# Two-layer encoder: rotary attention, dilated biased attention, and convolutional gated feed-forward

A Trainium2 kernel in Tile, and a series of changes to it. Each change is traced through the code, then its result is given.

The kernel keeps 256 token rows in `h` and runs rotary attention, a feed-forward block, dilated attention with a relative bias, and a second feed-forward block. `feed` loads a weight block into `raw` on the sync queue, ScalarE and VectorE split it into `wh` and `wl`, and TensorE accumulates three products per tile in PSUM banks of tag `acc`. Work that follows a projection is written as generators in the list `pending`: `start` runs one to its first yield, and each half of a `feed` without `by_m` calls `step`, which advances only `pending[0]` and, when that ends, the next one as well. Tile derives its dependences from the order in which the code emits instructions, and a tile takes its slot at its first write. `project2` feeds all but the last `late` blocks of two outputs, calls `drain()`, and only then feeds the rest.

## The inputs

The reference program's inputs, by name, type and shape:

~~~text
x: float32 [1, 256, 2048]
a_w_qkv: float32 [1, 2048, 3072]
a_w_o: float32 [1, 2048, 2048]
a_q_gain: float32 [1, 128]
a_k_gain: float32 [1, 128]
b_w_qkv: float32 [1, 2048, 9216]
b_w_o: float32 [1, 3072, 2048]
rel_bias: float32 [32, 24]
mix_norm: float32 [2, 2048]
ffn_norm: float32 [2, 2048]
w_up: float32 [2, 2048, 11264]
conv_w: float32 [2, 3, 11264]
conv_b: float32 [2, 11264]
w_down: float32 [2, 5632, 2048]
final_norm: float32 [2048]
~~~

## The kernel

This version passes the check below.

~~~python
from contextlib import ExitStack
import concourse.bass as bass
import concourse.tile as tile
from concourse import mybir
from concourse._compat import with_exitstack
F32 = mybir.dt.float32
F32R = mybir.dt.float32r
AF = mybir.ActivationFunctionType
ALU = mybir.AluOpType
AX = mybir.AxisListType
P = 128
D = 2048
NT = 256
NKT = D // P
EPS = 1e-6
NPAIR = 11
HALVES = ((0, 6), (6, 11))
SCALE = 128.0 ** -0.5
NRAW, NHL = 3, 3
AHEAD = 30
NWARM = 11
@with_exitstack
def tile_encoder(ctx: ExitStack, tc: tile.TileContext, x, xT, w_a, w_ao, q_gain, k_gain, w_b, w_bo,
                 rel_bias, gains, w_up, conv, w_down, final_norm, rope, ident_c, onehot, out):
    nc = tc.nc
    PS = bass.MemoryType.PSUM
    cpool = ctx.enter_context(tc.tile_pool(name="cpool", bufs=1))
    hpool = ctx.enter_context(tc.tile_pool(name="hpool", bufs=1))
    spool = ctx.enter_context(tc.tile_pool(name="spool", bufs=1))
    small = ctx.enter_context(tc.tile_pool(name="small", bufs=2))
    accp = ctx.enter_context(tc.tile_pool(name="accp", bufs=4, space=PS))
    psp = ctx.enter_context(tc.tile_pool(name="psp", bufs=4, space=PS))
    dpool = ctx.enter_context(tc.tile_pool(name="dpool", bufs=1, space=bass.MemoryType.DRAM))
    ident = cpool.tile([P, P], F32, name="ident")
    gain = cpool.tile([P, 4, NKT], F32, name="gain")
    nc.scalar.dma_start(gain, gains)
    nc.gpsimd.dma_start(ident, ident_c)
    h = hpool.tile([P, 2, D], F32, name="h")
    nhalf = cpool.tile([P, 8], F32, name="nhalf")
    nc.gpsimd.memset(nhalf, -0.5)
    uid = [0]
    def nm(s):
        uid[0] += 1
        return f"{s}_{uid[0]}"
    def ps_tile():
        return psp.tile([P, 512], F32, tag="ps", name=nm("ps"))
    turn = [0]
    def copy(o, i):
        turn[0] ^= 1
        if turn[0]:
            nc.scalar.activation(o, i, AF.Copy)
        else:
            nc.vector.tensor_copy(o, i)
    pending = []
    def start(gen):
        if next(gen, StopIteration) is not StopIteration:
            pending.append(gen)
    def step():
        while pending:
            if next(pending[0], StopIteration) is not StopIteration:
                return
            pending.pop(0)
    def drain():
        while pending:
            step()
    def feed(accs, lhs, wap, first, last, by_m=False, pieces=1):
        raw = spool.tile([P, 4, 512], F32, tag="raw", name=nm("raw"), bufs=NRAW)
        rawf, w = raw.rearrange("p a c -> p (a c)"), 2048 // pieces
        for i in range(pieces):
            nc.sync.dma_start(rawf[:, i * w:(i + 1) * w], wap[:, i * w:(i + 1) * w])
        def mms(order):
            for m, kt in order:
                (wh, wl), j = hls[kt // 2], kt % 2
                xh, xl = lhs[kt]
                st, sp = first and kt == 0, last and kt == 3
                c = slice(m * P, (m + 1) * P)
                nc.tensor.matmul(accs[m], xh[:, c], wh[:, j, :], start=st, stop=False)
                nc.tensor.matmul(accs[m], xh[:, c], wl[:, j, :], start=False, stop=False)
                nc.tensor.matmul(accs[m], xl[:, c], wh[:, j, :], start=False, stop=sp)
        hls = []
        for s in range(2):
            wh = spool.tile([P, 2, 512], F32R, tag="wh", name=nm("wh"), bufs=NHL)
            wl = spool.tile([P, 2, 512], F32R, tag="wl", name=nm("wl"), bufs=NHL)
            r = raw[:, 2 * s:2 * s + 2, :]
            with tc.high_priority(offset=AHEAD):
                nc.scalar.activation(wh, r, AF.Copy)
                nc.vector.tensor_tensor(wl, r, wh.bitcast(F32), ALU.subtract)
            hls.append((wh, wl))
            if not by_m:
                mms([(m, kt) for kt in (2 * s, 2 * s + 1) for m in range(2)])
                step()
        if by_m:
            mms([(m, kt) for m in range(2) for kt in range(4)])
    def new_acc():
        return [accp.tile([P, 512], F32, tag="acc", name=nm("acc")) for _ in range(2)]
    def project(w, n, lhs, kgs, by_m=False):
        accs = new_acc()
        for i, kg in enumerate(kgs):
            end = i == len(kgs) - 1
            feed(accs, [lhs[4 * kg + j] for j in range(4)], w[n, kg], i == 0, end, by_m and end)
        return accs
    def project2(w, n0, n1, lhs, kgs, late, first_done, hook=None):
        a0, a1 = new_acc(), new_acc()
        early = len(kgs) - late
        for k, part in enumerate((range(early), range(early, len(kgs)))):
            if k == 1:
                drain()
            for accs, n in ((a0, n0), (a1, n1)):
                for i in part:
                    kg = kgs[i]
                    if hook is not None:
                        hook(n == n0, kg)
                    feed(accs, [lhs[4 * kg + j] for j in range(4)], w[n, kg], i == 0, i == len(kgs) - 1,
                         pieces=2 if hook is not None and i == 0 and n == n0 else 1)
                if k == 1 and n == n0:
                    first_done(a0)
        return a1
    def split(hi, lo, src):
        if lo is None:
            copy(hi, src)
            return
        nc.scalar.activation(hi, src, AF.Copy)
        nc.vector.tensor_tensor(lo, src, hi.bitcast(F32), ALU.subtract)
    def split_scaled(hi, lo, src, sc):
        nc.scalar.activation(hi, src, AF.Copy, scale=sc)
        if lo is None:
            return
        nc.vector.scalar_tensor_tensor(lo, src, sc, hi.bitcast(F32), ALU.mult, ALU.subtract)
    def mm3(o, lhsT, rhs, ls, rs, start, stop):
        (lh, ll), (rh, rl) = lhsT, rhs
        if ll is None:
            nc.tensor.matmul(o, lh[ls], rh[rs], start=start, stop=stop)
            return
        nc.tensor.matmul(o, lh[ls], rh[rs], start=start, stop=False)
        nc.tensor.matmul(o, lh[ls], rl[rs], start=False, stop=False)
        nc.tensor.matmul(o, ll[ls], rh[rs], start=False, stop=stop)
    def pair_tile(pool, shape, tag, bufs=1, whole=False):
        if whole:
            return pool.tile(shape, F32, tag=tag + "h", name=nm(tag), bufs=bufs), None
        return tuple(pool.tile(shape, F32R, tag=tag + c, name=nm(tag + c), bufs=bufs) for c in "hl")
    def new_slot(kt):
        return (hpool.tile([P, NT], F32R, tag=f"ah{kt}", name=nm("ah")),
                hpool.tile([P, NT], F32R, tag=f"al{kt}", name=nm("al")))
    def new_slots(kts):
        return {kt: new_slot(kt) for kt in kts}
    def sumsq_cols(ss, n, junk):
        for m in range(2):
            nc.scalar.activation(junk(), h[:, m, n * 512:(n + 1) * 512], AF.Square,
                                 accum_out=ss[:, m, n:n + 1])
    def transpose_cols(hT, n, g):
        for kp in range(2):
            if kp:
                yield
            t = ps_tile()
            for j in range(2):
                kt = 4 * n + 2 * kp + j
                for m in range(2):
                    nc.tensor.transpose(t[:, j * NT + m * P:j * NT + (m + 1) * P],
                                        h[:, m, kt * P:(kt + 1) * P], ident)
            for j in range(2):
                kt = 4 * n + 2 * kp + j
                hi = hpool.tile([P, NT], F32R, tag=f"xh{kt}", name=nm("xh"))
                lo = hpool.tile([P, NT], F32R, tag=f"xl{kt}", name=nm("xl"))
                split_scaled(hi, lo, t[:, j * NT:(j + 1) * NT], gain[:, g, kt:kt + 1])
                hT[kt] = (hi, lo)
    def late_transpose(hT, n, g):
        for _ in range(2):
            yield
        yield from transpose_cols(hT, n, g)
    def rsqrt_mean(dst, ss, n):
        w = ss.shape[-1]
        ms = small.tile([P, w], F32, tag="ms", name=nm("ms"))
        nc.vector.tensor_scalar(ms, ss, 1.0 / n, EPS, op0=ALU.mult, op1=ALU.add)
        nc.gpsimd.tensor_tensor(dst, ms, nhalf[:, :w], ALU.pow)
    warm = spool.tile([P, 2, 512], F32R, tag="wl", name="warm", bufs=NHL)
    nc.vector.memset(warm[:, 0, :].bitcast(F32), 0.0)
    wps = ps_tile()
    for _ in range(NWARM):
        nc.tensor.matmul(wps, warm[:, 0, :P], warm[:, 0, :], start=True, stop=True)
    def finish_rstd(ss):
        tot = small.tile([P, 2], F32, tag="tot", name=nm("tot"))
        nc.vector.tensor_reduce(tot, ss, axis=AX.X, op=ALU.add)
        rstd = small.tile([P, 2], F32, tag="rstd", name=nm("rstd"))
        rsqrt_mean(rstd, tot, D)
        return rstd
    def add_residual(accs, n):
        for m in range(2):
            hs = h[:, m, n * 512:(n + 1) * 512]
            nc.vector.tensor_tensor(hs, accs[m], hs, ALU.add)
    def new_ss():
        return small.tile([P, 2, 4], F32, tag="ss", name=nm("ss"))
    def junk_of(pool):
        return lambda: pool.tile([P, 512], F32, tag="junk", name=nm("junk"))
    def ffn(l, hT, ss_in, g_next, last, side=None):
        with tc.tile_pool(name=nm("fpool"), bufs=1) as fp:
            junk = junk_of(fp)
            shifted = fp.tile([P, 2, 512], F32, name=nm("shifted"))
            nc.gpsimd.memset(shifted, 0.0)
            rstd = finish_rstd(ss_in)
            part = small.tile([P, 2], F32, tag="part", name=nm("part"), bufs=1)
            hTn, ss = {}, new_ss()
            if last:
                fin = fp.tile([P, D], F32, name="fin")
                nc.gpsimd.dma_start(fin, final_norm.partition_broadcast(P))
            blocks = [b for p in range(NPAIR) for b in (p, NPAIR + p)]
            rows, taps = [], []
            def load_row():
                if blocks:
                    rows.append(fp.tile([1, 4 * 512], F32, tag="row", name=nm("row")))
                    nc.gpsimd.dma_start(rows[0], conv[l, blocks.pop(0)])
            def load_taps():
                if rows:
                    taps.append(fp.tile([P, 4, 512], F32, tag="taps", name=nm("taps")))
                    nc.gpsimd.partition_broadcast(taps[0].rearrange("p a c -> p (a c)"), rows.pop())
                    load_row()
            load_row()
            load_taps()
            def up_post(accs, cg=None, after=None):
                u = fp.tile([P, 2, 512], F32, tag="u", name=nm("u"), bufs=2)
                for m in range(2):
                    nc.scalar.activation(u[:, m, :], accs[m], AF.Copy, scale=rstd[:, m:m + 1])
                yield
                nc.sync.dma_start(shifted[1:P, 0, :], u[0:P - 1, 1, :])
                nc.sync.dma_start(shifted[0:P - 1, 1, :], u[1:P, 0, :])
                w = taps.pop()
                cv = cg if cg is not None else fp.tile([P, 2, 512], F32, tag="cv", name=nm("cv"))
                b = fp.tile([P, 2, 512], F32, tag="b", name=nm("b"))
                c = fp.tile([P, 2, 512], F32, tag="c", name=nm("c"))
                nc.gpsimd.tensor_tensor(b, u, w[:, 0:2, :], ALU.mult)
                nc.gpsimd.tensor_tensor(b, b, w[:, 3:4, :].to_broadcast([P, 2, 512]), ALU.add)
                nc.vector.tensor_tensor(cv, u, w[:, 2:3, :].to_broadcast([P, 2, 512]), ALU.mult)
                yield
                yield
                nc.vector.tensor_tensor(c, shifted, w[:, 0:2, :], ALU.mult)
                load_taps()
                nc.vector.tensor_tensor(cv, cv, c, ALU.add)
                yield
                for m in range(2):
                    nc.vector.tensor_tensor(cv[:, m, :], cv[:, m, :], b[:, 1 - m, :], ALU.add)
                if cg is not None:
                    nc.scalar.activation(cv, cv, AF.Silu)
                if after is not None:
                    yield from after(cv)
            def glu(cg, cv, slots, k0):
                yield
                nc.vector.tensor_tensor(cg, cg, cv, ALU.mult)
                yield
                for cp in range(2):
                    yield
                    t = ps_tile()
                    for j in range(2):
                        for m in range(2):
                            c = 2 * cp + j
                            nc.tensor.transpose(t[:, j * NT + m * P:j * NT + (m + 1) * P],
                                                cg[:, m, c * P:(c + 1) * P], ident)
                    for j in range(2):
                        split(*slots[k0 + 2 * cp + j], t[:, j * NT:(j + 1) * NT])
            kgs = list(range(4))
            for hf, (p0, p1) in enumerate(HALVES):
                slots = {}
                for p in range(p0, p1):
                    slots.update(new_slots(range(4 * (p - p0), 4 * (p - p0) + 4)))
                    cg = fp.tile([P, 2, 512], F32, tag="cg", name=nm("cg"), bufs=2)
                    def after(cv, cg=cg, slots=slots, k0=4 * (p - p0)):
                        return glu(cg, cv, slots, k0)
                    if p == 0:
                        va = project2(w_up[l], p, NPAIR + p, hT, kgs, 1,
                                      lambda a, cg=cg: start(up_post(a, cg)))
                    else:
                        ga = project(w_up[l], p, hT, kgs)
                        start(up_post(ga, cg))
                        va = project(w_up[l], NPAIR + p, hT, kgs)
                    start(up_post(va, None, after))
                    if p == 1 and side is not None:
                        start(side())
                def done(accs, n):
                    if hf == 1 and last:
                        for m in range(2):
                            cols = slice(n * 512, (n + 1) * 512)
                            hs = h[:, m, cols]
                            nc.vector.tensor_tensor(hs, accs[m], hs, ALU.add)
                            if n < 3:
                                nc.scalar.activation(junk(), hs, AF.Square, accum_out=ss[:, m, n:n + 1])
                                nc.gpsimd.tensor_tensor(hs, hs, fin[:, cols], ALU.mult)
                            else:
                                nc.vector.scalar_tensor_tensor(junk(), hs, 1.0, hs, ALU.mult, ALU.mult,
                                                               accum_out=ss[:, m, n:n + 1])
                                finish(m)
                        if n == 2:
                            nc.vector.tensor_reduce(part, ss[:, :, :3], axis=AX.X, op=ALU.add)
                            nc.vector.tensor_scalar(part, part, 1.0 / D, EPS, op0=ALU.mult, op1=ALU.add)
                        return
                    add_residual(accs, n)
                    if hf == 1:
                        sumsq_cols(ss, n, junk)
                        start(late_transpose(hTn, n, g_next))
                def finish(m):
                    ms = small.tile([P, 1], F32, tag="ms", name=nm("ms"))
                    nc.vector.tensor_scalar(ms, ss[:, m, 3:4], 1.0 / D, part[:, m:m + 1],
                                            op0=ALU.mult, op1=ALU.add)
                    r = small.tile([P, 1], F32, tag="rstd", name=nm("rstd"))
                    nc.gpsimd.tensor_tensor(r, ms, nhalf[:, :1], ALU.pow)
                    for n in (3, 0, 1, 2):
                        hs = h[:, m, n * 512:(n + 1) * 512]
                        if n == 3:
                            nc.vector.scalar_tensor_tensor(hs, hs, r, fin[:, n * 512:(n + 1) * 512],
                                                           ALU.mult, ALU.mult)
                        elif n == 0 or m == 0:
                            nc.scalar.activation(hs, hs, AF.Copy, scale=r)
                        else:
                            nc.vector.tensor_scalar(hs, hs, r, None, op0=ALU.mult)
                        eng = nc.scalar if m == 1 and n % 2 == 0 else nc.sync
                        eng.dma_start(out.rearrange("(p m) c -> m p c", m=2)[m, :, n * 512:(n + 1) * 512], hs)
                np_ = p1 - p0
                wd = w_down[l][:, p0:p1]
                done(project2(wd, 0, 1, slots, list(range(np_)), 1, lambda a: done(a, 0)), 1)
                for n in (2, 3):
                    done(project(wd, n, slots, list(range(np_)), last and hf == 1 and n == 3), n)
        return hTn, ss
    def out_proj(w, slots, kgs, late, g_next, junk):
        hTn, ss = {}, new_ss()
        def done(accs, n):
            add_residual(accs, n)
            sumsq_cols(ss, n, junk)
            start(late_transpose(hTn, n, g_next))
        done(project2(w, 0, 1, slots, kgs, late, lambda a: done(a, 0)), 1)
        for n in (2, 3):
            done(project(w, n, slots, kgs), n)
        return hTn, ss
    def evac_scaled(pool, accs, rstd, bufs=2):
        o = pool.tile([P, 2, 512], F32, tag="stg", name=nm("stg"), bufs=bufs)
        for m in range(2):
            nc.scalar.activation(o[:, m, :], accs[m], AF.Copy, scale=rstd[:, m:m + 1])
        return o
    def evac_split(pool, accs, rstd, whole=False):
        hi, lo = pair_tile(pool, [P, 2, 512], "v", 1, whole)
        for m in range(2):
            split_scaled(hi[:, m, :], lo if lo is None else lo[:, m, :], accs[m], rstd[:, m:m + 1])
        return hi, lo
    def heads_T(o, s):
        for hp in range(2):
            if hp:
                yield
            t = ps_tile()
            for j in range(2):
                for m in range(2):
                    i = 2 * hp + j
                    nc.tensor.transpose(t[:, j * NT + m * P:j * NT + (m + 1) * P],
                                        s[:, m, i * P:(i + 1) * P], ident)
            hi, lo = (v if v is None else v[:, 2 * hp:2 * hp + 2, :].rearrange("p a c -> p (a c)") for v in o)
            split(hi, lo, t)
    def mixer_a():
        with tc.tile_pool(name="apool", bufs=1) as ap:
            junk = junk_of(ap)
            hT, ss_in = {}, new_ss()
            kgs = list(range(4))
            rp = ap.tile([P, 2, 2, P], F32, name="rp")
            gbs = [ap.tile([P, P], F32, name=f"gb{i}") for i in range(2)]
            tabs = {}
            rstd = []
            def tables():
                nc.sync.dma_start(rp, rope)
                for (nme, g), gb in zip((("k", k_gain), ("q", q_gain)), gbs):
                    nc.sync.dma_start(gb, g.partition_broadcast(P))
                    ct = ap.tile([P, 2, P], F32, name="ct_" + nme)
                    st = ap.tile([P, 2, P], F32, name="st_" + nme)
                    gv = gb.rearrange("p (f e c) -> p f e c", f=2, e=2)
                    for m in range(2):
                        nc.gpsimd.tensor_tensor(ct[:, m, :], rp[:, 0, m, :], gb, ALU.mult)
                        so = st[:, m, :].rearrange("p (f e c) -> p f e c", f=2, e=2)
                        si = rp[:, 1, m, :].rearrange("p (f e c) -> p f e c", f=2, e=2)
                        for e in range(2):
                            nc.gpsimd.tensor_tensor(so[:, :, e, :], si[:, :, e, :], gv[:, :, 1 - e, :], ALU.mult)
                    tabs[nme] = (ct, st)
            def load_xT(n):
                xt = ap.tile([P, 4, NT], F32, tag=("qTh", "qTl", "vh", "vl")[n], name=nm("xt"))
                nc.sync.dma_start(xt, xT[:, 4 * n:4 * n + 4, :])
                for j in range(4):
                    kt = 4 * n + j
                    hT[kt] = (hpool.tile([P, NT], F32R, tag=f"xh{kt}", name=nm("xh")),
                              hpool.tile([P, NT], F32R, tag=f"xl{kt}", name=nm("xl")))
                    split_scaled(*hT[kt], xt[:, j, :], gain[:, 0, kt:kt + 1])
            def load_x(n):
                nc.sync.dma_start(h[:, :, n * 512:(n + 1) * 512],
                                  x[:, n * 512:(n + 1) * 512].rearrange("(p m) c -> p m c", m=2))
                sumsq_cols(ss_in, n, junk)
            def hook(first_block, kg):
                if first_block and kg < 3:
                    load_xT(kg)
                elif first_block:
                    load_x(2)
                    load_x(3)
                    rstd.append(finish_rstd(ss_in))
                elif kg == 0:
                    load_xT(3)
                elif kg == 1:
                    load_x(0)
                    tables()
                elif kg == 2:
                    load_x(1)
            def qk_post(accs, which):
                s = evac_scaled(ap, accs, rstd[0], 1)
                ct, st = tabs[which]
                ssq = small.tile([P, 8], F32, tag="ssq", name=nm("ssq"))
                r = small.tile([P, 8], F32, tag="rqk", name=nm("rqk"), bufs=3)
                ro = ap.tile([P, 2, 512], F32, tag="ro", name=nm("ro"))
                t2 = ap.tile([P, 2, 512], F32, tag="t2", name=nm("t2"))
                sq = ap.tile([P, 2, 512], F32, tag="sq", name=nm("sq"))
                for m in range(2):
                    nc.scalar.activation(sq[:, m, :], accs[m], AF.Square, scale=rstd[0][:, m:m + 1])
                rv, sv = (t.rearrange("p m (a c) -> p m a c", a=4) for t in (ro, s))
                nc.vector.tensor_tensor(rv, sv, ct[:, :, None, :].to_broadcast([P, 2, 4, P]), ALU.mult)
                for m in range(2):
                    t5, s5 = (t[:, m, :].rearrange("p (a f e c) -> p a f e c", a=4, f=2, e=2) for t in (t2, s))
                    st5 = st[:, m, :].rearrange("p (f e c) -> p f e c", f=2, e=2)
                    for e in range(2):
                        nc.gpsimd.tensor_tensor(t5[:, :, :, e, :], s5[:, :, :, 1 - e, :],
                                                st5[:, None, :, e, :].to_broadcast([P, 4, 2, 32]), ALU.mult)
                nc.vector.tensor_tensor(ro, ro, t2, ALU.add)
                nc.vector.tensor_reduce(ssq, sq.rearrange("p m (a c) -> p (m a) c", a=4), axis=AX.X, op=ALU.add)
                rsqrt_mean(r, ssq, P)
                return ro, r
            slots = new_slots(range(16))
            kT = pair_tile(ap, [P, 4, NT], "kT")
            def k_gen(accs):
                ro, rk = qk_post(accs, "k")
                for m in range(2):
                    kv = ro[:, m, :].rearrange("p (a c) -> p a c", a=4)
                    nc.vector.tensor_tensor(kv, kv, rk[:, 4 * m:4 * m + 4, None].to_broadcast([P, 4, P]),
                                            ALU.mult)
                yield
                yield
                yield from heads_T(kT, ro)
            va = project2(w_a, 4, 5, hT, kgs, 1, lambda a: start(k_gen(a)), hook)
            v = evac_split(ap, va, rstd[0])
            def attend(g, accs):
                ro, rq = qk_post(accs, "q")
                nc.vector.tensor_scalar(rq, rq, SCALE, None, op0=ALU.mult)
                rqv = rq.rearrange("p (m a) -> p m a", m=2)
                qT = pair_tile(ap, [P, 4, NT], "qT")
                yield
                yield
                yield
                for _ in heads_T(qT, ro):
                    pass
                prs, pTs, ots = {}, {}, {}
                for k in range(6):
                    yield
                    if k < 4:
                        i = k
                        s = ps_tile()
                        for m in range(2):
                            mm3(s[:, m * NT:(m + 1) * NT], qT, kT,
                                (slice(None), i, slice(m * P, (m + 1) * P)), (slice(None), g), True, True)
                        mx = small.tile([P, 2], F32, tag="mx", name=nm("mx"), bufs=3)
                        nc.vector.tensor_reduce(mx, s.rearrange("p (m c) -> p m c", m=2), axis=AX.X,
                                                op=ALU.max, negate=True)
                        nc.vector.tensor_tensor(mx, mx, rqv[:, :, i], ALU.mult)
                        pr = ap.tile([P, 2, NT], F32, tag="pr", name=nm("pr"), bufs=2)
                        l = small.tile([P, 2], F32, tag="l", name=nm("l"), bufs=3)
                        for m in range(2):
                            nc.scalar.activation(pr[:, m, :], s[:, m * NT:(m + 1) * NT], AF.Exp,
                                                 bias=mx[:, m:m + 1], scale=rq[:, 4 * m + i:4 * m + i + 1],
                                                 accum_out=l[:, m:m + 1])
                        nc.vector.reciprocal(l, l)
                        for m in range(2):
                            nc.vector.tensor_scalar(pr[:, m, :], pr[:, m, :], l[:, m:m + 1], None, op0=ALU.mult)
                        prs[i] = pr
                    if 1 <= k < 5:
                        i = k - 1
                        pr = prs.pop(i)
                        t = ps_tile()
                        for m in range(2):
                            for kt in range(2):
                                nc.tensor.transpose(t[:, kt * NT + m * P:kt * NT + (m + 1) * P],
                                                    pr[:, m, kt * P:(kt + 1) * P], ident)
                        pTs[i] = pair_tile(ap, [P, 2 * NT], "pT", 2)
                        split(pTs[i][0], pTs[i][1], t)
                    if k >= 2:
                        i = k - 2
                        pT = pTs.pop(i)
                        if i % 2 == 0:
                            ot = ps_tile()
                        j = i % 2
                        for kt in range(2):
                            mm3(ot[:, j * NT:(j + 1) * NT], v, pT,
                                (slice(None), kt, slice(g * P, (g + 1) * P)),
                                (slice(None), slice(kt * NT, (kt + 1) * NT)), kt == 0, kt == 1)
                        hi, lo = slots[4 * g + i]
                        split(hi, lo, ot[:, j * NT:(j + 1) * NT])
            for g in range(4):
                start(attend(g, project(w_a, g, hT, kgs)))
            return out_proj(w_ao, slots, kgs, 1, 1, junk)
    scr0 = dpool.tile([8, P, 512], F32, name="scr0")
    scr1 = dpool.tile([16, P, 256], F32, name="scr1")
    def bias_lines():
        with tc.tile_pool(name="lpool", bufs=1) as lp:
            oh = lp.tile([P, 1024], F32, name="oh")
            nc.gpsimd.dma_start(oh, onehot)
            rb = lp.tile([P, 24], F32, name="rb")
            nc.gpsimd.memset(rb, 0.0)
            nc.gpsimd.memset(rb[32:33, :], -1e30)
            nc.gpsimd.dma_start(rb[:32, :], rel_bias)
            lh = lp.tile([P, 24, 32], F32, name="lh")
            nc.vector.tensor_copy(lh, rb[:, :, None].to_broadcast([P, 24, 32]))
            for b in range(6):
                for _ in range(4):
                    yield
                c0, w = ((0, 512), (512, 256), (768, 256))[b // 2]
                t = ps_tile()
                nc.tensor.matmul(t[:, :w], lh[:, 4 * b:4 * b + 4, :].rearrange("p a r -> p (a r)"),
                                 oh[:, c0:c0 + w], start=True, stop=True)
                ln = lp.tile([P, 512], F32, tag="ln", name=nm("ln"), bufs=2)
                nc.vector.tensor_copy(ln[:, :w], t[:, :w])
                dst = scr0[4 * b:4 * b + 4] if b < 2 else scr1[4 * (b - 2):4 * (b - 2) + 4]
                for i in range(4):
                    nc.gpsimd.dma_start(dst[:, 32 * i:32 * i + 32, :], ln[:, :w])
    def mixer_b(hT, ss_in):
        with tc.tile_pool(name="bpool", bufs=1) as bp:
            junk = junk_of(bp)
            rstd = finish_rstd(ss_in)
            slots = {}
            kgs = list(range(4))
            bt0 = bp.tile([P, 4, 2, NT], F32, name="bt0")
            btg = [bp.tile([P, 4, P], F32, name=f"btg{g}") for g in range(2)]
            def biases(hf, g):
                if g == 0:
                    for m in range(2):
                        for b in range(2):
                            rho, sig = divmod(255 + b - m, 2)
                            src = bass.AP(tensor=scr0.tensor,
                                          offset=scr0.offset + 4 * hf * P * 512 + sig * 256 + rho,
                                          ap=[[511, P], [P * 512, 4], [1, P]])
                            nc.gpsimd.dma_start(bt0[:, :, m, b * P:(b + 1) * P], src)
                    return [bt0[:, i] for i in range(4)]
                bt = btg[g - 1]
                src = bass.AP(tensor=scr1.tensor,
                              offset=scr1.offset + ((g - 1) * 8 + 4 * hf) * P * 256 + 127,
                              ap=[[255, P], [P * 256, 4], [1, P]])
                nc.gpsimd.dma_start(bt, src)
                return [bt[:, i] for i in range(4)]
            allp = slice(None)
            for hf in range(2):
                nmx = small.tile([P, 3, 8], F32, tag="nmx", name=nm("nmx"))
                lsum = small.tile([P, 3, 8], F32, tag="lsum", name=nm("lsum"))
                nmv = nmx.rearrange("p g (m a) -> p g m a", m=2)
                probs = []
                e = small.tile([P, 3, 8], F32, tag="e", name=nm("e"))
                def k_gen(accs, kT):
                    ks = evac_scaled(bp, accs, rstd)
                    yield
                    yield
                    yield from heads_T(kT, ks)
                def s_gen(g, accs, kT, bts, nmx=nmx, lsum=lsum, nmv=nmv, probs=probs, e=e):
                    qs = evac_scaled(bp, accs, rstd)
                    qT = pair_tile(bp, [P, 4, NT], "qT", 1, g > 0)
                    yield
                    yield
                    yield from heads_T(qT, qs)
                    W = NT if g == 0 else P
                    for i in range(4):
                        yield
                        s = ps_tile()
                        for m in range(2):
                            ks_ = (allp, i) if g == 0 else (allp, i, slice(m * P, (m + 1) * P))
                            mm3(s[:, m * W:(m + 1) * W], qT, kT, (allp, i, slice(m * P, (m + 1) * P)), ks_,
                                True, True)
                        lg = bp.tile([P, 2, NT], F32, tag="lg", name=nm("lg"), bufs=2)
                        lgv = lg[:, :, :W]
                        b = bts[i] if g == 0 else bts[i][:, None, :].to_broadcast([P, 2, P])
                        nc.vector.scalar_tensor_tensor(lgv, s[:, :2 * W].rearrange("p (m c) -> p m c", m=2),
                                                       SCALE, b, ALU.mult, ALU.add)
                        nc.vector.tensor_reduce(nmv[:, g, :, i], lgv, axis=AX.X, op=ALU.max, negate=True)
                        sl = (2 * g + 1) * 4 + i
                        if g == 0:
                            pr = [hpool.tile([P, NT], F32, tag=f"a{c}{sl}", name=nm("pr")) for c in "hl"]
                        else:
                            pt = hpool.tile([P, NT], F32, tag=f"ah{sl}", name=nm("pr"))
                            pr = [pt[:, :P], pt[:, P:]]
                        for m in range(2):
                            c = 4 * m + i
                            nc.scalar.activation(pr[m], lg[:, m, :W], AF.Exp, bias=nmx[:, g, c:c + 1],
                                                 accum_out=lsum[:, g, c:c + 1])
                        probs.append(pr)
                    if g < 2:
                        return
                    mn = small.tile([P, 8], F32, tag="mn", name=nm("mn"))
                    nc.vector.tensor_tensor(mn, nmx[:, 0, :], nmx[:, 1, :], ALU.min)
                    nc.vector.tensor_tensor(mn, mn, nmx[:, 2, :], ALU.min)
                    nc.vector.tensor_tensor(e, mn[:, None, :].to_broadcast([P, 3, 8]), nmx, ALU.subtract)
                    nc.scalar.activation(e, e, AF.Exp)
                    nc.vector.tensor_tensor(lsum, lsum, e, ALU.mult)
                    nc.vector.tensor_tensor(mn, lsum[:, 0, :], lsum[:, 1, :], ALU.add)
                    nc.vector.tensor_tensor(mn, mn, lsum[:, 2, :], ALU.add)
                    nc.vector.reciprocal(mn, mn)
                    nc.vector.tensor_tensor(e, e, mn[:, None, :].to_broadcast([P, 3, 8]), ALU.mult)
                def v_gen(g, accs, hf=hf, probs=probs, e=e):
                    v = evac_split(bp, accs, rstd, g > 0)
                    pTs = {}
                    yield
                    for k in range(5):
                        yield
                        if k < 4:
                            i = k
                            pr = probs[4 * g + i]
                            t = ps_tile()
                            for m in range(2):
                                c = 4 * m + i
                                nc.vector.tensor_scalar(pr[m], pr[m], e[:, g, c:c + 1], None, op0=ALU.mult)
                                for kt in range(2 if g == 0 else 1):
                                    nc.tensor.transpose(t[:, kt * NT + m * P:kt * NT + (m + 1) * P],
                                                        pr[m][:, kt * P:(kt + 1) * P], ident)
                            pT = pTs[i] = pair_tile(bp, [P, 2 * NT], "pT", 2, g > 0)
                            n = 2 * NT if g == 0 else NT
                            split(pT[0][:, :n], pT[1] if pT[1] is None else pT[1][:, :n], t[:, :n])
                        if k >= 1:
                            i = k - 1
                            j = i % 2
                            pT = pTs.pop(i)
                            if j == 0:
                                o = ps_tile()
                            for kt in range(2):
                                vs = (allp, kt, slice(i * P, (i + 1) * P))
                                if g == 0:
                                    mm3(o[:, j * NT:(j + 1) * NT], v, pT, vs,
                                        (allp, slice(kt * NT, (kt + 1) * NT)), kt == 0, kt == 1)
                                else:
                                    mm3(o[:, j * NT + kt * P:j * NT + (kt + 1) * P], v, pT, vs,
                                        (allp, slice(kt * P, (kt + 1) * P)), True, True)
                            sl = (2 * g + hf) * 4 + i
                            slots[sl] = new_slot(sl)
                            hi, lo = slots[sl]
                            split(hi, lo, o[:, j * NT:(j + 1) * NT])
                for g in range(3):
                    bts = biases(hf, g)
                    ka = project(w_b, 6 * g + 2 + hf, hT, kgs)
                    kT = pair_tile(bp, [P, 4, NT], "kT", 1, g > 0)
                    start(k_gen(ka, kT))
                    start(s_gen(g, project(w_b, 6 * g + hf, hT, kgs), kT, bts))
                for g in range(3):
                    start(v_gen(g, project(w_b, 6 * g + 4 + hf, hT, kgs)))
            return out_proj(w_bo, slots, [0, 2, 4, 1, 3, 5], 3, 3, junk)
    hT, ss = mixer_a()
    hT, ss = ffn(0, hT, ss, 2, False, bias_lines)
    hT, ss = mixer_b(hT, ss)
    ffn(1, hT, ss, None, True)
def _bucket(rel):
    import numpy as np
    nb, exact = 16, 8
    n = np.abs(rel)
    nf = np.maximum(n, 1).astype(np.float32)
    big = exact + (np.log(nf / np.float32(exact)) / np.float32(np.log(1024 / exact))
                   * np.float32(nb - exact)).astype(np.int32)
    big = np.minimum(big, nb - 1)
    return np.where(rel > 0, nb, 0) + np.where(n < exact, n, big)
def _constants():
    import numpy as np
    t = np.arange(NT)
    inv = (np.float32(10000.0) ** (-np.arange(32, dtype=np.float32) / np.float32(32))).astype(np.float32)
    rope = np.zeros((P, 2, 2, P), np.float32)
    for half, pos in ((0, t // 64), (1, t % 64)):
        ang = pos.astype(np.float32)[:, None] * inv[None, :]
        c, s = np.cos(ang), np.sin(ang)
        b = 64 * half
        for tab, q1, q2 in ((0, c, c), (1, -s, s)):
            rope[:, tab, :, b:b + 64] = np.concatenate([q1, q2], axis=1).reshape(P, 2, 64)
    oh = np.zeros((P, 1024), np.float32)
    pos = np.arange(512)
    rel = pos - 255
    row = np.where(np.abs(rel) <= 64, _bucket(rel), 32)
    oh[row, (pos % 2) * 256 + pos // 2] = 1.0
    pos = np.arange(255)
    rel = 2 * (pos - 127)
    for c, dil in ((512, 4), (768, 16)):
        oh[np.where(rel % dil == 0, _bucket(rel), 32), c + pos] = 1.0
    return rope, np.eye(P, dtype=np.float32), oh
def _pack(w):
    k, n = w.shape
    return w.reshape(k // 512, 4, P, n // 512, 512).transpose(3, 0, 2, 1, 4).reshape(n // 512, k // 512, P, 2048)
def kernel(**inputs):
    import numpy as np
    import concourse.bacc as _bacc
    import concourse.tile as _tile
    from concourse.bass_utils import run_bass_kernel_spmd as _run
    a = {k: np.asarray(v) for k, v in inputs.items()}
    rope, eye, oh = _constants()
    mn, fn = a["mix_norm"], a["ffn_norm"]
    gains = np.stack([mn[0], fn[0], mn[1], fn[1]]).reshape(4, NKT, P).transpose(2, 0, 1)
    conv = np.concatenate([a["conv_w"], a["conv_b"][:, None, :]], axis=1)
    conv = conv[:, [0, 2, 1, 3]].reshape(2, 4, 2 * NPAIR, 512).transpose(0, 2, 1, 3).reshape(2, 2 * NPAIR, 1, 2048)
    ins = [
        ("x", a["x"].reshape(NT, D)),
        ("xT", a["x"].reshape(P, 2, NKT, P).transpose(3, 2, 1, 0).reshape(P, NKT, NT)),
        ("w_a", _pack(a["a_w_qkv"][0])),
        ("w_ao", _pack(a["a_w_o"][0])),
        ("q_gain", a["a_q_gain"][0]),
        ("k_gain", a["a_k_gain"][0]),
        ("w_b", _pack(a["b_w_qkv"][0])),
        ("w_bo", _pack(a["b_w_o"][0])),
        ("rel_bias", a["rel_bias"]),
        ("gains", gains),
        ("w_up", np.stack([_pack(a["w_up"][l]) for l in range(2)])),
        ("conv", conv),
        ("w_down", np.stack([_pack(a["w_down"][l]) for l in range(2)])),
        ("final_norm", a["final_norm"]),
        ("rope", rope),
        ("ident", eye),
        ("onehot", oh),
    ]
    nc = _bacc.Bacc("TRN2", target_bir_lowering=False, num_devices=1)
    arrays, args = {}, []
    for name, v in ins:
        v = np.ascontiguousarray(v)
        arrays[f"in_{name}_dram"] = v
        args.append(nc.dram_tensor(f"in_{name}_dram", v.shape, mybir.dt.from_np(v.dtype), kind="ExternalInput").ap())
    args.append(nc.dram_tensor("out_0_dram", (NT, D), F32, kind="ExternalOutput").ap())
    with _tile.TileContext(nc) as tc:
        tile_encoder(tc, *args)
    r = _run(nc, [arrays], core_ids=[0])
    return r.results[0]["out_0_dram"].reshape(1, NT, D)
~~~

## The check

Each version is built for the chip and then run in the instruction-level simulator with its race detector on. The run must end, and the outputs must be finite and agree with the reference within bounds. A version can fail by a data race (a PSUM bank conflict among them), a semaphore race, a deadlock, NaN or inf, wrong values, a read of memory that it has not written, or a refusal by the build. The simulator fills memory that was never written with NaN and refuses most reads of bytes that still belong to an earlier tile. Tile gives a tile its slot at its first write; tiles of one tag take their slots in the order in which the code first writes them, while other ready work may be reordered; a deadlock over slots is found when the kernel is built.

## Change 1, to the kernel above

~~~diff
--- before.py
+++ after.py
@@ -33,11 +33,13 @@
     dpool = ctx.enter_context(tc.tile_pool(name="dpool", bufs=1, space=bass.MemoryType.DRAM))
     ident = cpool.tile([P, P], F32, name="ident")
     gain = cpool.tile([P, 4, NKT], F32, name="gain")
+    nhalf = cpool.tile([P, 8], F32, name="nhalf")
+    act0 = cpool.tile([P, 8], F32, name="act0")
+    nc.gpsimd.memset(nhalf, -0.5)
     nc.scalar.dma_start(gain, gains)
+    nc.scalar.activation(act0, nhalf, AF.Copy)
     nc.gpsimd.dma_start(ident, ident_c)
     h = hpool.tile([P, 2, D], F32, name="h")
-    nhalf = cpool.tile([P, 8], F32, name="nhalf")
-    nc.gpsimd.memset(nhalf, -0.5)
     uid = [0]
     def nm(s):
         uid[0] += 1
@@ -63,15 +65,17 @@
     def drain():
         while pending:
             step()
-    def feed(accs, lhs, wap, first, last, by_m=False, pieces=1):
+    def feed(accs, lhs, kg, wap, first, last, by_m=False, pieces=1, mid=None):
         raw = spool.tile([P, 4, 512], F32, tag="raw", name=nm("raw"), bufs=NRAW)
         rawf, w = raw.rearrange("p a c -> p (a c)"), 2048 // pieces
         for i in range(pieces):
             nc.sync.dma_start(rawf[:, i * w:(i + 1) * w], wap[:, i * w:(i + 1) * w])
+            if mid is not None:
+                mid(i)
         def mms(order):
             for m, kt in order:
                 (wh, wl), j = hls[kt // 2], kt % 2
-                xh, xl = lhs[kt]
+                xh, xl = lhs[4 * kg + kt]
                 st, sp = first and kt == 0, last and kt == 3
                 c = slice(m * P, (m + 1) * P)
                 nc.tensor.matmul(accs[m], xh[:, c], wh[:, j, :], start=st, stop=False)
@@ -83,8 +87,10 @@
             wl = spool.tile([P, 2, 512], F32R, tag="wl", name=nm("wl"), bufs=NHL)
             r = raw[:, 2 * s:2 * s + 2, :]
             with tc.high_priority(offset=AHEAD):
-                nc.scalar.activation(wh, r, AF.Copy)
-                nc.vector.tensor_tensor(wl, r, wh.bitcast(F32), ALU.subtract)
+                for i in range(max(pieces // 2, 1)):
+                    c = slice(i, i + 1) if pieces == 4 else slice(0, 2)
+                    nc.scalar.activation(wh[:, c], r[:, c], AF.Copy)
+                    nc.vector.tensor_tensor(wl[:, c], r[:, c], wh[:, c].bitcast(F32), ALU.subtract)
             hls.append((wh, wl))
             if not by_m:
                 mms([(m, kt) for kt in (2 * s, 2 * s + 1) for m in range(2)])
@@ -97,7 +103,7 @@
         accs = new_acc()
         for i, kg in enumerate(kgs):
             end = i == len(kgs) - 1
-            feed(accs, [lhs[4 * kg + j] for j in range(4)], w[n, kg], i == 0, end, by_m and end)
+            feed(accs, lhs, kg, w[n, kg], i == 0, end, by_m and end)
         return accs
     def project2(w, n0, n1, lhs, kgs, late, first_done, hook=None):
         a0, a1 = new_acc(), new_acc()
@@ -108,10 +114,9 @@
             for accs, n in ((a0, n0), (a1, n1)):
                 for i in part:
                     kg = kgs[i]
-                    if hook is not None:
-                        hook(n == n0, kg)
-                    feed(accs, [lhs[4 * kg + j] for j in range(4)], w[n, kg], i == 0, i == len(kgs) - 1,
-                         pieces=2 if hook is not None and i == 0 and n == n0 else 1)
+                    mid = hook and hook(n == n0, kg)
+                    feed(accs, lhs, kg, w[n, kg], i == 0, i == len(kgs) - 1,
+                         pieces=4 if hook and i < 2 else 2 if hook else 1, mid=mid)
                 if k == 1 and n == n0:
                     first_done(a0)
         return a1
@@ -374,19 +379,31 @@
                     tabs[nme] = (ct, st)
             def load_xT(n):
                 xt = ap.tile([P, 4, NT], F32, tag=("qTh", "qTl", "vh", "vl")[n], name=nm("xt"))
-                nc.sync.dma_start(xt, xT[:, 4 * n:4 * n + 4, :])
-                for j in range(4):
+                def load(j0, j1):
+                    nc.sync.dma_start(xt[:, j0:j1, :], xT[:, 4 * n + j0:4 * n + j1, :])
+                def prep(j):
                     kt = 4 * n + j
                     hT[kt] = (hpool.tile([P, NT], F32R, tag=f"xh{kt}", name=nm("xh")),
                               hpool.tile([P, NT], F32R, tag=f"xl{kt}", name=nm("xl")))
                     split_scaled(*hT[kt], xt[:, j, :], gain[:, 0, kt:kt + 1])
+                if n > 0:
+                    load(0, 4)
+                    for j in range(4):
+                        prep(j)
+                    return None
+                load(0, 1)
+                def mid(i):
+                    if i < 3:
+                        load(i + 1, i + 2)
+                    prep(i)
+                return mid
             def load_x(n):
                 nc.sync.dma_start(h[:, :, n * 512:(n + 1) * 512],
                                   x[:, n * 512:(n + 1) * 512].rearrange("(p m) c -> p m c", m=2))
                 sumsq_cols(ss_in, n, junk)
             def hook(first_block, kg):
                 if first_block and kg < 3:
-                    load_xT(kg)
+                    return load_xT(kg)
                 elif first_block:
                     load_x(2)
                     load_x(3)
~~~

The change splits the first attention weight loads and the first xT block into smaller DMAs interleaved through a mid callback, looks up lhs inside mms, and adds an early ScalarE copy into act0. Two things are to be checked: whether every hT entry is stored and written before mms reads lhs[4 * kg + kt], and whether the slices c fill all of wh and wl for each value of pieces.

For `kg` 0 of the first block `load_xT(0)` issues `load(0, 1)` and returns `mid`. `pieces` is 4, so `feed` calls `mid(0)` to `mid(3)`; each issues `load(i + 1, i + 2)` for i below 3, then `prep(i)`. Every `prep(j)` therefore follows the DMA of its row of `xt`, and hT[0] to hT[3] are stored and split before the loop over `s` calls `mms`. For `kg` 1 and 2 the hook loads and prepares four entries before `feed`. hT[12] to hT[15] come from `load_xT(3)` at the second block's `kg == 0`, and `kg` 3 is fed only in the `k == 1` part. The other projections look up the same entries as before, only later, so `lhs[4 * kg + kt]` always finds a written pair.

With `pieces` 4 the inner loop runs twice, with `c` 0:1 and 1:2. With 2 and 1, `max(pieces // 2, 1)` is 1 and `c` is 0:2. Both rows of `wh` and `wl` are filled each time. The `c` in `mms` is local to it.

`act0` copies `nhalf`, whose memset is emitted first.

Verdict: it passes the check.

Result: the version passed the check.

## Change 2, to the kernel above

~~~diff
--- before.py
+++ after.py
@@ -19,6 +19,7 @@
 NRAW, NHL = 3, 3
 AHEAD = 30
 NWARM = 11
+NTAPS = 1
 @with_exitstack
 def tile_encoder(ctx: ExitStack, tc: tile.TileContext, x, xT, w_a, w_ao, q_gain, k_gain, w_b, w_bo,
                  rel_bias, gains, w_up, conv, w_down, final_norm, rope, ident_c, onehot, out):
@@ -202,45 +203,34 @@
             if last:
                 fin = fp.tile([P, D], F32, name="fin")
                 nc.gpsimd.dma_start(fin, final_norm.partition_broadcast(P))
-            blocks = [b for p in range(NPAIR) for b in (p, NPAIR + p)]
-            rows, taps = [], []
-            def load_row():
-                if blocks:
-                    rows.append(fp.tile([1, 4 * 512], F32, tag="row", name=nm("row")))
-                    nc.gpsimd.dma_start(rows[0], conv[l, blocks.pop(0)])
-            def load_taps():
-                if rows:
-                    taps.append(fp.tile([P, 4, 512], F32, tag="taps", name=nm("taps")))
-                    nc.gpsimd.partition_broadcast(taps[0].rearrange("p a c -> p (a c)"), rows.pop())
-                    load_row()
-            load_row()
-            load_taps()
-            def up_post(accs, cg=None, after=None):
+            def taps(blk):
+                row = fp.tile([1, 4 * 512], F32, tag="row", name=nm("row"))
+                nc.gpsimd.dma_start(row, conv[l, blk])
+                w = fp.tile([P, 4, 512], F32, tag="taps", name=nm("taps"), bufs=NTAPS)
+                nc.gpsimd.partition_broadcast(w.rearrange("p a c -> p (a c)"), row)
+                return w
+            def up_post(accs, w, cv, gate, after=None):
                 u = fp.tile([P, 2, 512], F32, tag="u", name=nm("u"), bufs=2)
                 for m in range(2):
                     nc.scalar.activation(u[:, m, :], accs[m], AF.Copy, scale=rstd[:, m:m + 1])
-                yield
-                nc.sync.dma_start(shifted[1:P, 0, :], u[0:P - 1, 1, :])
-                nc.sync.dma_start(shifted[0:P - 1, 1, :], u[1:P, 0, :])
-                w = taps.pop()
-                cv = cg if cg is not None else fp.tile([P, 2, 512], F32, tag="cv", name=nm("cv"))
+                nc.scalar.dma_start(shifted[1:P, 0, :], u[0:P - 1, 1, :])
+                nc.scalar.dma_start(shifted[0:P - 1, 1, :], u[1:P, 0, :])
                 b = fp.tile([P, 2, 512], F32, tag="b", name=nm("b"))
                 c = fp.tile([P, 2, 512], F32, tag="c", name=nm("c"))
                 nc.gpsimd.tensor_tensor(b, u, w[:, 0:2, :], ALU.mult)
                 nc.gpsimd.tensor_tensor(b, b, w[:, 3:4, :].to_broadcast([P, 2, 512]), ALU.add)
+                yield
                 nc.vector.tensor_tensor(cv, u, w[:, 2:3, :].to_broadcast([P, 2, 512]), ALU.mult)
                 yield
                 yield
                 nc.vector.tensor_tensor(c, shifted, w[:, 0:2, :], ALU.mult)
-                load_taps()
                 nc.vector.tensor_tensor(cv, cv, c, ALU.add)
-                yield
                 for m in range(2):
                     nc.vector.tensor_tensor(cv[:, m, :], cv[:, m, :], b[:, 1 - m, :], ALU.add)
-                if cg is not None:
+                if gate:
                     nc.scalar.activation(cv, cv, AF.Silu)
                 if after is not None:
-                    yield from after(cv)
+                    yield from after()
             def glu(cg, cv, slots, k0):
                 yield
                 nc.vector.tensor_tensor(cg, cg, cv, ALU.mult)
@@ -261,16 +251,20 @@
                 for p in range(p0, p1):
                     slots.update(new_slots(range(4 * (p - p0), 4 * (p - p0) + 4)))
                     cg = fp.tile([P, 2, 512], F32, tag="cg", name=nm("cg"), bufs=2)
-                    def after(cv, cg=cg, slots=slots, k0=4 * (p - p0)):
+                    cv = fp.tile([P, 2, 512], F32, tag="cv", name=nm("cv"))
+                    def after(cg=cg, cv=cv, slots=slots, k0=4 * (p - p0)):
                         return glu(cg, cv, slots, k0)
+                    wg = taps(p)
                     if p == 0:
                         va = project2(w_up[l], p, NPAIR + p, hT, kgs, 1,
-                                      lambda a, cg=cg: start(up_post(a, cg)))
+                                      lambda a, wg=wg, cg=cg: start(up_post(a, wg, cg, True)))
+                        wv = taps(NPAIR + p)
                     else:
                         ga = project(w_up[l], p, hT, kgs)
-                        start(up_post(ga, cg))
+                        start(up_post(ga, wg, cg, True))
+                        wv = taps(NPAIR + p)
                         va = project(w_up[l], NPAIR + p, hT, kgs)
-                    start(up_post(va, None, after))
+                    start(up_post(va, wv, cv, False, after))
                     if p == 1 and side is not None:
                         start(side())
                 def done(accs, n):
~~~

The change loads taps per block in the pair loop, allocates cv there, and issues the shifted DMAs and the b products before the first yield of up_post. Two things are to be checked: whether each up_post emits its read of shifted before the next up_post emits DMAs into it, and whether the single taps slot passes from wg to wv without a wait that cannot end.

`up_post` now emits its two DMAs into `shifted` inside `start`, while `nc.vector.tensor_tensor(c, shifted, w[:, 0:2, :], ALU.mult)` comes on the third advance after that. At p = 0 the gate generator is started by `first_done`, with `pending` just drained. Only `feed` of the second output's last block follows, and its two halves give two steps. `start(up_post(va, wv, cv, False, after))` then emits the value block's DMAs. The gate's read of `shifted` is emitted afterwards, so Tile orders it behind those writes: the gate taps multiply the value block's neighbouring rows. This happens in both layers. In layer 0 it recurs from p = 2, where `bias_lines` stands ahead of the gate generator.

The `taps` slot is held by `wg` until the gate's `c` has read it. That read needs `shifted`, thus the value block's `u`, which takes the second `u` slot and needs no `wv`. Gate 2's read in layer 0 also follows gate 3's DMAs, whose `u` takes the slot that gate 2's own products free. The wait for the slot ends.

The build and the run finish, with a wrong gate convolution.

Verdict: it gives wrong values.

Result: the version gave wrong values.

~~~text
output 0 (1, 256, 2048): relative error 6.110e-01 (under 2e-2 is asked for); farthest at (0, 116, 1577): -15.428811073303223 for 48.15645980834961
~~~

## Change 3, on top of change 1

~~~diff
--- before.py
+++ after.py
@@ -62,8 +62,8 @@
             if next(pending[0], StopIteration) is not StopIteration:
                 return
             pending.pop(0)
-    def drain():
-        while pending:
+    def drain(keep=0):
+        while len(pending) > keep:
             step()
     def feed(accs, lhs, kg, wap, first, last, by_m=False, pieces=1, mid=None):
         raw = spool.tile([P, 4, 512], F32, tag="raw", name=nm("raw"), bufs=NRAW)
@@ -196,6 +196,10 @@
         return small.tile([P, 2, 4], F32, tag="ss", name=nm("ss"))
     def junk_of(pool):
         return lambda: pool.tile([P, 512], F32, tag="junk", name=nm("junk"))
+    def block_T(o, s, b, g):
+        rows, cols = slice(32 * g, 32 * g + 32), slice(32 * b, 32 * b + 32)
+        nc.vector.transpose(o[cols].rearrange("p a (m t) -> p a m t", m=2)[:, :, :, rows],
+                            s[rows].rearrange("p m (a c) -> p a m c", c=P)[:, :, :, cols])
     def ffn(l, hT, ss_in, g_next, last, side=None):
         with tc.tile_pool(name=nm("fpool"), bufs=1) as fp:
             junk = junk_of(fp)
@@ -249,17 +253,14 @@
             def glu(cg, cv, slots, k0):
                 yield
                 nc.vector.tensor_tensor(cg, cg, cv, ALU.mult)
-                yield
-                for cp in range(2):
+                cT = fp.tile([P, 4, NT], F32, tag="b", name=nm("cT"))
+                for b in range(4):
                     yield
-                    t = ps_tile()
-                    for j in range(2):
-                        for m in range(2):
-                            c = 2 * cp + j
-                            nc.tensor.transpose(t[:, j * NT + m * P:j * NT + (m + 1) * P],
-                                                cg[:, m, c * P:(c + 1) * P], ident)
-                    for j in range(2):
-                        split(*slots[k0 + 2 * cp + j], t[:, j * NT:(j + 1) * NT])
+                    for g in range(4):
+                        block_T(cT, cg, b, g)
+                yield
+                for j in range(4):
+                    split(*slots[k0 + j], cT[:, j, :])
             kgs = list(range(4))
             for hf, (p0, p1) in enumerate(HALVES):
                 slots = {}
@@ -317,6 +318,7 @@
                         eng = nc.scalar if m == 1 and n % 2 == 0 else nc.sync
                         eng.dma_start(out.rearrange("(p m) c -> m p c", m=2)[m, :, n * 512:(n + 1) * 512], hs)
                 np_ = p1 - p0
+                drain(1)
                 wd = w_down[l][:, p0:p1]
                 done(project2(wd, 0, 1, slots, list(range(np_)), 1, lambda a: done(a, 0)), 1)
                 for n in (2, 3):
@@ -521,7 +523,7 @@
             lh = lp.tile([P, 24, 32], F32, name="lh")
             nc.vector.tensor_copy(lh, rb[:, :, None].to_broadcast([P, 24, 32]))
             for b in range(6):
-                for _ in range(4):
+                for _ in range(2):
                     yield
                 c0, w = ((0, 512), (512, 256), (768, 256))[b // 2]
                 t = ps_tile()
~~~

The change transposes the gated product with VectorE 32×32 blocks into cT, which shares the tag b, drains pending down to one generator before the down projection, and shortens the waits in bias_lines. Two things are to be checked: whether the generator kept by drain(1) writes only slots read after project2's own drain(), and whether block_T puts every block of cg at its transposed place in cT.

`pending` is first in, first out, and the last `start` before `drain(1)` is that of the last pair's value generator; `side()` was started at p = 1. The one kept therefore writes slots 20 to 23 in the first half (`k0` = 20) and 16 to 19 in the second. `project2` with `late` 1 feeds blocks 0 to 4 of 6, or 0 to 3 of 5, before its `drain()`, which touches slots 0 to 19, or 0 to 15. Every generator that writes those has ended by the end of `drain(1)`, and the kept one has ended by the end of `drain()`.

`block_T` reads partitions 32g to 32g+31, channels 32b to 32b+31 of each 128, as eight 32×32 blocks, and writes element (32b+i, a, m, 32g+j) from row 32g+j, half m, channel 128a+32b+i. The skill's VectorE page says the engine transposes 32×32 blocks. Four b and four g cover `cT`, all before the splits.

In tag `b`, a block's `b` is last read before its `cT` is written, and the next `b` is emitted after the splits. `bias_lines` ends within layer 0.

Verdict: it passes the check.

Result: the version passed the check.

## Change 4, on top of change 3

~~~diff
--- before.py
+++ after.py
@@ -240,8 +240,9 @@
                 nc.vector.tensor_tensor(cv, u, w[:, 2:3, :].to_broadcast([P, 2, 512]), ALU.mult)
                 yield
                 yield
-                nc.vector.tensor_tensor(c, shifted, w[:, 0:2, :], ALU.mult)
+                nc.gpsimd.tensor_tensor(c, shifted, w[:, 0:2, :], ALU.mult)
                 load_taps()
+                yield
                 nc.vector.tensor_tensor(cv, cv, c, ALU.add)
                 yield
                 for m in range(2):
~~~

The change moves the product of shifted and the taps from VectorE to GpSimd and adds one yield before c is added to cv. Two things are to be checked: whether the two u slots can always be handed on while up_post generators queue in pending behind bias_lines, and whether c is computed from its own block's shifted and w before either is overwritten.

An `up_post` emits its last reads of `u` on its first advance after `start`. A gate generator now ends on its 5th advance, a value generator on its 11th, `bias_lines` on its 12th. When p = 2 begins, gate 1 has one advance left. Eight steps finish it and give value 1 eight advances. The next eight finish value 1 and give `bias_lines` six. Gate 2 and value 2 now hold both slots. In p = 3's first projection `bias_lines` ends on step 6, and that step also emits gate 2's `u` reads, before `start` writes gate 3's `u`. Value 2's reads come on step 2 of the next projection, before value 3's `u`. A later pair adds 5 + 11 advances against 16 steps, with each hand-over free, so the queue does not grow and every `u` finds a slot whose reads are emitted.

`c` is emitted on the third advance, just before `load_taps()`, whose broadcast waits for the one `taps` slot. The next block's DMAs into `shifted` are emitted on its own first advance, after this generator has ended. `c` reads its own rows.

Verdict: it passes the check.

Result: the version passed the check.

## Change 5, on top of change 3

~~~diff
--- before.py
+++ after.py
@@ -62,8 +62,8 @@
             if next(pending[0], StopIteration) is not StopIteration:
                 return
             pending.pop(0)
-    def drain(keep=0):
-        while len(pending) > keep:
+    def drain():
+        while pending:
             step()
     def feed(accs, lhs, kg, wap, first, last, by_m=False, pieces=1, mid=None):
         raw = spool.tile([P, 4, 512], F32, tag="raw", name=nm("raw"), bufs=NRAW)
@@ -253,13 +253,15 @@
             def glu(cg, cv, slots, k0):
                 yield
                 nc.vector.tensor_tensor(cg, cg, cv, ALU.mult)
+                yield
                 cT = fp.tile([P, 4, NT], F32, tag="b", name=nm("cT"))
                 for b in range(4):
                     yield
                     for g in range(4):
                         block_T(cT, cg, b, g)
-                yield
                 for j in range(4):
+                    if j % 2 == 0:
+                        yield
                     split(*slots[k0 + j], cT[:, j, :])
             kgs = list(range(4))
             for hf, (p0, p1) in enumerate(HALVES):
@@ -318,7 +320,6 @@
                         eng = nc.scalar if m == 1 and n % 2 == 0 else nc.sync
                         eng.dma_start(out.rearrange("(p m) c -> m p c", m=2)[m, :, n * 512:(n + 1) * 512], hs)
                 np_ = p1 - p0
-                drain(1)
                 wd = w_down[l][:, p0:p1]
                 done(project2(wd, 0, 1, slots, list(range(np_)), 1, lambda a: done(a, 0)), 1)
                 for n in (2, 3):
@@ -523,7 +524,7 @@
             lh = lp.tile([P, 24, 32], F32, name="lh")
             nc.vector.tensor_copy(lh, rb[:, :, None].to_broadcast([P, 24, 32]))
             for b in range(6):
-                for _ in range(2):
+                for _ in range(4):
                     yield
                 c0, w = ((0, 512), (512, 256), (768, 256))[b // 2]
                 t = ps_tile()
~~~

The change removes drain(1) before the down projection, restores four yields per block in bias_lines, adds a yield before cT, and spreads the splits in glu over two steps. Two things are to be checked: whether glu has emitted its splits into every slot that project2 reads before its drain(), and whether cT and the b tiles of later up_post calls take their shared slot in a satisfiable order.

A value generator now takes 12 advances: blocks of `cT` on 7 to 10, splits 0 and 1 on 11, splits 2 and 3 on 12. A gate takes 4. `bias_lines`, queued at p = 1, takes 24. It has five when p = 3 begins and 21 when p = 4 begins, with gates and values 2 and 3 waiting behind it. It ends on step 3 of p = 4. After p = 5, gate 4 has had two advances, and value 4, gate 5 and value 5 wait. Nothing drains between p = 5 and the down projection. `project2` reads blocks 0 to 4 early. Blocks 0 to 3 give eight steps: gate 4 ends on the second, and value 4 reaches its 7th advance. Block 4 then emits matmuls on `slots[16]` and `slots[17]`, while the splits into them are emitted on advance 11. No write precedes the read of that `ah` tile, so there is nothing to wait for.

In tag `b`, `cT` follows its block's last read of `b`, and the next `b` follows the splits, so that slot's order can be met. The matmul reads unwritten bytes.

Verdict: it reads memory that it has not written, or goes out of bounds.

Result: the version read memory that it had not written, or went out of bounds.

~~~text
RuntimeError: Attempt to read data for sbuf tensor ah_788_3895 (id: 707) accessed memory that's uninitialized
~~~

## Change 6, on top of change 3

~~~diff
--- before.py
+++ after.py
@@ -62,8 +62,8 @@
             if next(pending[0], StopIteration) is not StopIteration:
                 return
             pending.pop(0)
-    def drain(keep=0):
-        while len(pending) > keep:
+    def drain():
+        while pending:
             step()
     def feed(accs, lhs, kg, wap, first, last, by_m=False, pieces=1, mid=None):
         raw = spool.tile([P, 4, 512], F32, tag="raw", name=nm("raw"), bufs=NRAW)
@@ -258,8 +258,9 @@
                     yield
                     for g in range(4):
                         block_T(cT, cg, b, g)
-                yield
                 for j in range(4):
+                    if j % 2 == 0:
+                        yield
                     split(*slots[k0 + j], cT[:, j, :])
             kgs = list(range(4))
             for hf, (p0, p1) in enumerate(HALVES):
@@ -318,7 +319,6 @@
                         eng = nc.scalar if m == 1 and n % 2 == 0 else nc.sync
                         eng.dma_start(out.rearrange("(p m) c -> m p c", m=2)[m, :, n * 512:(n + 1) * 512], hs)
                 np_ = p1 - p0
-                drain(1)
                 wd = w_down[l][:, p0:p1]
                 done(project2(wd, 0, 1, slots, list(range(np_)), 1, lambda a: done(a, 0)), 1)
                 for n in (2, 3):
@@ -523,7 +523,7 @@
             lh = lp.tile([P, 24, 32], F32, name="lh")
             nc.vector.tensor_copy(lh, rb[:, :, None].to_broadcast([P, 24, 32]))
             for b in range(6):
-                for _ in range(2):
+                for _ in range(4):
                     yield
                 c0, w = ((0, 512), (512, 256), (768, 256))[b // 2]
                 t = ps_tile()
~~~

The change removes drain(1) before the down projection, restores four yields per block in bias_lines, and emits the splits of glu in two steps. Two things are to be checked: whether the one slot of tag b passes between cT and the next up_post's b without a deadlock, and whether the splits for all early kgs are emitted before project2 reads those slots.

Only `pending[0]` advances. A value generator's `b` is last read in its adds on advance 4, `cT` is first written on advance 6, and its splits end on advance 11; the next `up_post` first writes its `b` after that. Each holder of the slot is finished by instructions emitted before the next first write. Some `u` tiles are written while the reads of the block two before, such as gate 2 or value 2, are still queued. Their slot waits only for that block's first advance, which needs nothing from later blocks, so no circle closes.

`bias_lines` takes 24 advances and has 22 when p = 4 begins. It ends on step 2 there. After p = 5 value 4 has had two advances, with gate 5 and value 5 behind it. Blocks 0 to 3 of the down projection give eight steps, so value 4 reaches advance 10 and emits the splits into slots 16 and 17. Block 4's first half reads those two. Its `step()` is advance 11, which emits slots 18 and 19, and the second half reads them. Slots 20 to 23 are read after `drain()`. In the other halves no `bias_lines` is queued, and only the last pair's value generator is pending when the down projection begins.

Verdict: it passes the check.

Result: the version passed the check.

## Change 7, to the kernel above

~~~diff
--- before.py
+++ after.py
@@ -215,15 +215,14 @@
                     load_row()
             load_row()
             load_taps()
-            def up_post(accs, cg=None, after=None):
+            def up_post(accs, cv, gate, after=None):
                 u = fp.tile([P, 2, 512], F32, tag="u", name=nm("u"), bufs=2)
                 for m in range(2):
                     nc.scalar.activation(u[:, m, :], accs[m], AF.Copy, scale=rstd[:, m:m + 1])
-                yield
                 nc.sync.dma_start(shifted[1:P, 0, :], u[0:P - 1, 1, :])
                 nc.sync.dma_start(shifted[0:P - 1, 1, :], u[1:P, 0, :])
+                yield
                 w = taps.pop()
-                cv = cg if cg is not None else fp.tile([P, 2, 512], F32, tag="cv", name=nm("cv"))
                 b = fp.tile([P, 2, 512], F32, tag="b", name=nm("b"))
                 c = fp.tile([P, 2, 512], F32, tag="c", name=nm("c"))
                 nc.gpsimd.tensor_tensor(b, u, w[:, 0:2, :], ALU.mult)
@@ -237,10 +236,10 @@
                 yield
                 for m in range(2):
                     nc.vector.tensor_tensor(cv[:, m, :], cv[:, m, :], b[:, 1 - m, :], ALU.add)
-                if cg is not None:
+                if gate:
                     nc.scalar.activation(cv, cv, AF.Silu)
                 if after is not None:
-                    yield from after(cv)
+                    yield from after()
             def glu(cg, cv, slots, k0):
                 yield
                 nc.vector.tensor_tensor(cg, cg, cv, ALU.mult)
@@ -261,16 +260,17 @@
                 for p in range(p0, p1):
                     slots.update(new_slots(range(4 * (p - p0), 4 * (p - p0) + 4)))
                     cg = fp.tile([P, 2, 512], F32, tag="cg", name=nm("cg"), bufs=2)
-                    def after(cv, cg=cg, slots=slots, k0=4 * (p - p0)):
+                    cv = fp.tile([P, 2, 512], F32, tag="cv", name=nm("cv"))
+                    def after(cg=cg, cv=cv, slots=slots, k0=4 * (p - p0)):
                         return glu(cg, cv, slots, k0)
                     if p == 0:
                         va = project2(w_up[l], p, NPAIR + p, hT, kgs, 1,
-                                      lambda a, cg=cg: start(up_post(a, cg)))
+                                      lambda a, cg=cg: start(up_post(a, cg, True)))
                     else:
                         ga = project(w_up[l], p, hT, kgs)
-                        start(up_post(ga, cg))
+                        start(up_post(ga, cg, True))
                         va = project(w_up[l], NPAIR + p, hT, kgs)
-                    start(up_post(va, None, after))
+                    start(up_post(va, cv, False, after))
                     if p == 1 and side is not None:
                         start(side())
                 def done(accs, n):
~~~

The change issues the shifted DMAs before the first yield of up_post rather than after it, and allocates cv in the pair loop, passing it in with a gate flag. Two things are to be checked: whether the single cv slot is released by glu before the next pair's cv is written, and whether each up_post emits its read of shifted before the following up_post emits DMAs into it.

The `cv` tile is first written on a value generator's first advance, and the earlier `cv` is last read by the product in `glu`, on advance 5 of a generator that must end first. That slot passes on.

`start` emits the DMAs into `shifted`; `c` reads it on advance 3. `bias_lines` takes 24 advances from p = 1, so gate 2, value 2, gate 3 and value 3 are all started before gate 2's `c` is emitted in p = 4. That `c` follows value 3's DMAs, which need value 3's `u`. Tag `u` has two slots; gate 2's passes to gate 3, leaving value 2 and gate 3 as holders. Value 2's `u` is kept for its `b` and `cv` products, which need the `taps` tile of the `load_taps()` after gate 2's `c`; gate 3's needs a still later one. `taps` has one slot, held by gate 2's `w` until that same `c` reads it. The circle is closed, and `acc`, `wh` and `raw` fill behind it.

At p = 0 the gate gets two steps before value 0's DMAs, which would give wrong values, but the build meets the slots first.

Verdict: it deadlocks.

Result: the version deadlocked.

~~~text
DeadlockException: Deadlock detected!
Tile taps_811_3900 (needed by I-3901, InstPartitionBroadcast from kernel.py::214) is waiting for a slot of tag 'taps' of pool 'fpool_518' (bufs=1); all of that tag's slots are held by taps_686_3261.
Tile row_812_3902 (needed by I-3903, InstDMACopy from kernel.py::210) is waiting for a slot of tag 'row' of pool 'fpool_518' (bufs=1); all of that tag's slots are held by row_687_3263.
Tile u_795_3864 (needed by I-3865, InstActivation from kernel.py::221) is waiting for a slot of tag 'u' of pool 'fpool_518' (bufs=2); all of that tag's slots are held by u_729_3530, u_766_3699.
Tile acc_836_4054 (needed by I-4062, InstMatmult from kernel.py::77) is waiting for a slot of tag 'acc' of pool 'accp' (bufs=4); all of that tag's slots are held by acc_767_3704, acc_768_3705, acc_806_3879, acc_807_3880.
[cut]
~~~
